# A change to a kernel

A Trainium2 kernel in raw Bass. Each change is traced through the code before it is run; then its result is given, and at the end why.

## The inputs

From the reference program:

~~~python
D_MODEL = 1024
BATCH = 1
SEQ = 256
DEPTH = 1
HEAD_DIM = 64
BLK = 128
A_GROUPS = ((128, 1), (512, 4), (2048, 16))
A_HEADS = 4
B_Q_HEADS = 8
B_KV_HEADS = 2
B_WINDOW = 128
C_HEADS = 4
N_BRANCH = 3
NUM_BUCKETS = 32
MAX_DISTANCE = max(w for w, _ in A_GROUPS)
D_FF = 4 * D_MODEL
CONV_WIDTH = 3
EPS = 1e-6
A_WIDTH = A_HEADS * HEAD_DIM
B_WIDTH = B_Q_HEADS * HEAD_DIM
C_WIDTH = C_HEADS * HEAD_DIM
B_GROUP = B_Q_HEADS // B_KV_HEADS
N_A_GROUP_HEADS = len(A_GROUPS) * A_HEADS
N_BIAS_HEADS = N_A_GROUP_HEADS + B_Q_HEADS
A_QKV_COLS = 3 * N_A_GROUP_HEADS * HEAD_DIM
B_Q_COLS = B_WIDTH
B_KV_COLS = 2 * B_KV_HEADS * HEAD_DIM
C_QKV_COLS = 3 * C_WIDTH
GATE_COLS = N_BRANCH * D_MODEL
OFF_B_Q = A_QKV_COLS
OFF_B_KV = OFF_B_Q + B_Q_COLS
OFF_C = OFF_B_KV + B_KV_COLS
OFF_GATE = OFF_C + C_QKV_COLS
IN_COLS = OFF_GATE + GATE_COLS
SCALE = HEAD_DIM ** -0.5
DEPTH_2 = 2
NA_HEADS = 8
GQA_Q_HEADS = 8
GQA_KV_HEADS = 2
GRID_W = 64
NA_WIN_ROWS = 8
NA_WIN_COLS = 16
def setup_inputs(seed=0):
    out = dict(first_inputs(seed))
    for name, value in second_inputs(seed + 1).items():
        if name != "x":
            out[name + "_2"] = value
    return out
def setup_inputs(seed=0):
    import zlib
    import numpy as np
    out = dict(_drawn_inputs(seed))
    spreads = {}
    factors = {'sinks': 4.972,
     'conv_b': 3.249,
     'norm_mix_2': 8.0,
     'gate_bias_2': 8.0,
     'qk_norm_2': 8.0,
     'na_rpb_2': 6.713,
     'swa_sink_2': 8.0,
     'norm_ffn_2': 8.0}
    for name, (base, spread) in spreads.items():
        noise = np.random.default_rng([zlib.crc32(name.encode()), seed]).standard_normal(out[name].shape)
        drawn = base * np.exp(spread * noise) if base else spread * noise
        out[name] = __import__('jax').numpy.asarray(drawn.astype(out[name].dtype))
    for name, factor in factors.items():
        out[name] = (out[name] * factor).astype(out[name].dtype)
    return out
~~~

## The kernel

This version passes the check below. Parts that the changes do not touch are left out, as marked.

~~~python
from contextlib import ExitStack, contextmanager
from itertools import product as product_of, zip_longest
import numpy as np
import concourse.bass as bass
from concourse import mybir
F32 = mybir.dt.float32
F32R = mybir.dt.float32r
BF16 = mybir.dt.bfloat16
U32 = mybir.dt.uint32
ACT = mybir.ActivationFunctionType
ALU = mybir.AluOpType
AX = mybir.AxisListType
P = 128
D = 1024
S = 256
TT = S // P
KC = D // P
HD = 64
# ... lines 19 to 21 left out
LOWEST = -3.0e38
GC = 256
GW = KC * GC
HW = GW // 2
HC = KC // 2
SLOTS = 3
IN_QKV, IN_GATE, BR, WO = 15, 12, 4, 4
FF_BLOCKS = 32
TOK_1 = (6, 7, 8, 14)
G_GATE = IN_QKV
G_BR = IN_QKV + IN_GATE
G_WO = G_BR + BR
G_FF = G_WO + WO
G_LAYER = G_FF + FF_BLOCKS + FF_BLOCKS // 2
L_PROJ, L_GATE, L_PQ = 9, 8, 8
LG_GATE = L_PROJ
LG_BR = LG_GATE + L_GATE
LG_WO = LG_BR + BR
# ... lines 40 to 45 stand in the diff
F_BODY = 6
assert L_HALVES % SLOTS == 0 and F_BODY % SLOTS == 0
A_H, A_G, B_H, C_H = 4, 3, 8, 4
NB_BUCKETS = 32
BANDS_PARTS = 5
BANDS_PART = (A_H * A_G + B_H) * S // BANDS_PARTS
WO_ORDER = [(0, 0), (1, 0), (0, 1), (1, 1)] + [(g, h) for g in range(2, WO) for h in range(2)]
WO_HALVES = [2 * g + h for g, h in WO_ORDER]
NQ = 8
QK_HEADS = 3 * NQ + 2
QKW = QK_HEADS * HD
EARLY = 2
ROWS = 4
GRID_W = 64
RPB_R, RPB_C = 15, 31
RPB_PAD = 2 * GRID_W - 1
NA_KK = 6
PH = 8
# ... lines 64 to 78 left out
C_ID, C_BM, C_NB, C_NA, C_SW, C_COS, C_SIN, C_IOTA, C_END = np.cumsum(
    [0, P, S, S, GRID_W, TT * S, TT * 32, TT * 32, TOPK]).tolist()
P_G1, P_G2, P_BG, P_CV, P_SK, P_POST, P_FPOST, P_END = np.cumsum(
    [0, KC, KC, 24, FF_BLOCKS * 8, B_H, D, D]).tolist()
Q_G, Q_BG, Q_SK, Q_QKN, Q_GF, Q_KEYS, Q_END = np.cumsum(
    [0, KC, 16, NQ, QKW, D, 2 * NKEY]).tolist()
# ... lines 85 to 105 left out
        before = self.base + self.n
# ... lines 107 to 113 left out
def build(nc, x_in, wstream, consts, bands, par1, par2, rpb, experts, out):
    ctx = ExitStack()
    with ctx:
# ... lines 117 to 122 left out
        FH, FL = sb("feat_hi", [P, KC, S], F32R), sb("feat_lo", [P, KC, S], F32R)
        W = sb("weights", [P, SLOTS, HW])
        WH, WL = sb("weights_hi", [P, SLOTS, HW], F32R), sb("weights_lo", [P, SLOTS, HW], F32R)
        FGH, FGL = sb("ff_gated_hi", [P, 2, S], F32R), sb("ff_gated_lo", [P, 2, S], F32R)
        CONST = sb("consts", [P, C_END])
        PAR = sb("params", [P, max(P_END, Q_END)])
# ... lines 129 to 134 left out
        ps = ctx.enter_context(nc.psum_tensor("ps", [P, 8 * 512], F32))
        na_rows = nc.dram_tensor("na_rows", [LAYERS, P, NQ, NA_KK * GRID_W], F32).ap()
        def carve(region, at, *shape):
            n = int(np.prod(shape))
# ... lines 139 to 145 left out
        before = CONST[:, C_BM:C_BM + S]
# ... lines 147 to 152 left out
        MT, w0 = carve(work, w0, KC, S)
        Y, w0 = carve(work, w0, TT, D)
        GT, w0 = carve(work, w0, 24, S)
# ... lines 156 to 171 left out
        QK, b0 = carve(arena, b0, TT, QKW)
        qkT, b0 = carve(arena, b0, QK_HEADS // 2, S)
        va, b0 = carve(arena, b0, TT, NQ * HD)
        vb, b0 = carve(arena, b0, TT, P)
# ... lines 176 to 200 left out
        HELD, _ = carve(arena, c0, len(PQ_HELD), HW)
        junk = HN
        def bank(b, n=1):
            return ps[:, b * 512:(b + n) * 512]
# ... lines 205 to 209 left out
        half_done, squares1 = sem("half_done"), sem("squares1")
# ... lines 211 to 215 left out
        lproj_taken = sem("layer_proj_taken")
# ... lines 217 to 243 left out
        class Norm:
            def __init__(self, name):
# ... lines 246 to 252 left out
                self.hT = sem(name + "_hT")
        n_attn, n_post, n_ffn, n_fpost = Norm("n_attn"), Norm("n_post"), Norm("n_ffn"), Norm("n_fpost")
        n_mix, n_peer = Norm("n_mix"), Norm("n_peer")
        def root_table(col):
            nc.scalar.activation(SMALL[:, col:col + 1], ident[:, 0:1], ACT.Sqrt)
        EARLY_D = (WO - 1) * GC
# ... lines 259 to 263 left out
        def norm_act(act, nm, src, l, ready=None, between=None, rows=False, first=0, one=None):
# ... lines 265 to 275 left out
            if rows:
                act.wait_ge(nm.rstd, l + 1)
                nc.scalar.activation(HN[:, 1, :], X[:, 1, :], ACT.Copy, scale=rstd[:, 1:2]).then_inc(nm.hn, 1)
# ... lines 279 to 291 left out
        def norm_dve_pre(dve, nm, l, gain_fm, gain_tok, first=None, at=0, split=None):
# ... lines 293 to 301 left out
            for b in range(4):
                dve.wait_ge(nm.hi, 4 * l + b + 1)
                if gain_fm is None:
                    ins = nc.vector.tensor_tensor(two(FL, b), bank(b), two(FH, b), ALU.subtract)
# ... lines 306 to 309 left out
                ins.then_inc(nm.hT, 1)
# ... lines 311 to 313 left out
        def norm_act_hi(act, nm, l, gain_fm, first=None, at=0):
            if first is not None:
                split_hi(act, first, at)
            for b in range(4):
                act.wait_ge(nm.xp, 4 * l + b + 1)
                if gain_fm is None:
                    ins = nc.scalar.activation(two(FH, b), bank(b), ACT.Copy)
                else:
                    for c in (2 * b, 2 * b + 1):
                        ins = nc.scalar.activation(FH[:, c, :], ps[:, c * S:(c + 1) * S], ACT.Copy, scale=gain_fm[:, c:c + 1])
# ... lines 324 to 327 left out
        def keep_warm(pe, turns, b=4):
            with pe.Fori(0, turns):
                for _ in range(4):
                    nc.tensor.matmul(bank(b), ZERO[:, 0:P], ZERO[:, :], start=True, stop=True)
# ... lines 332 to 354 left out
        def held(n):
            q = (n - L_HALF) % L_HALVES - 2 * LG_PQ
            return q - PQ_HELD[0] if n >= L_HALF and q in PQ_HELD else None
        def raw(n):
            return W[:, n % SLOTS, :] if held(n) is None else HELD[:, held(n), :]
        def split_hi(act, n, at=0):
            per = 0 if isinstance(at, int) else at.landed
            base = 0 if isinstance(at, int) else at.halves
            if held(n) is None:
                late = HELD_TURNS if n > L_HALF + 2 * LG_PQ + PQ_HELD[-1] else 0
# ... lines 365 to 367 left out
            if n >= SLOTS:
                act.wait_ge(half_done, base + n - SLOTS + 1)
            nc.scalar.activation(WH[:, n % SLOTS, :], raw(n), ACT.Copy).then_inc(w_hi, 1)
        def split_lo(dve, n, at=0):
            base = 0 if isinstance(at, int) else at.halves
            dve.wait_ge(w_hi, base + n + 1)
            nc.vector.tensor_tensor(WL[:, n % SLOTS, :], raw(n), WH[:, n % SLOTS, :], ALU.subtract).then_inc(w_lo, 1)
        def split_pe(pe, n, at=0):
            base = 0 if isinstance(at, int) else at.halves
            pe.wait_ge(w_lo, base + n + 1)
            return WH[:, n % SLOTS, :], WL[:, n % SLOTS, :]
        class At:
            def __init__(self, i, halves, held_turns=0):
                self.layer, self.halves, self.landed = i, i * halves, i * (16 * (halves // SLOTS - held_turns))
        def product(out, stat, mov, start, stop):
            nc.tensor.matmul(out, stat[0], mov[0], start=start, stop=False)
            nc.tensor.matmul(out, stat[0], mov[1], start=False, stop=False)
            return nc.tensor.matmul(out, stat[1], mov[0], start=False, stop=stop)
        def cols(pair, at, n):
            return tuple(x[:, at:at + n] for x in pair)
        def feat(c, at, n):
            return FH[:, c, at:at + n], FL[:, c, at:at + n]
        def group_fm(pe, g, b, at=0, parts=(range(KC),), also=None, done=0):
            for h in range(2):
                w = split_pe(pe, 2 * g + h, at)
                for j, chunks in enumerate(parts):
                    if j == 0 and h < done:
                        continue
                    for c in chunks:
                        if also and h == 0:
                            also(c)
                        ins = product(ps[:, (b + j) * 512 + h * S:(b + j) * 512 + (h + 1) * S], cols(w, c * P, P), feat(c, 0, S),
                                      c == chunks[0], c == chunks[-1])
                ins.then_inc(half_done, 1)
        def half_fm(pe, n, b, h, at=0):
            w = split_pe(pe, n, at)
            for c in range(KC):
                ins = product(ps[:, b * 512 + h * S:b * 512 + (h + 1) * S], cols(w, c * P, P), feat(c, 0, S), c == 0, c == KC - 1)
            ins.then_inc(half_done, 1)
        def half_tok(pe, n, b, h, at=0, also=None):
            if h == 0:
                nc.tensor.matmul(bank(b), ZERO[:, 0:P], ZERO[:, :], start=True, stop=False)
            w = split_pe(pe, n, at)
            for t in range(TT):
                for c in range(h * HC, (h + 1) * HC):
                    if also and t == 0:
                        also(c)
                    ins = product(ps[:, b * 512 + t * GC:b * 512 + (t + 1) * GC], feat(c, t * P, P), cols(w, c % HC * GC, GC),
                                  False, c == KC - 1 and t == TT - 1)
            ins.then_inc(half_done, 1)
# ... lines 418 to 423 stand in the diff
                self.pTr, self.pTt = pTr, pTt
                self.batches, self.fills = len(batches), fills
                self.lows = 0
                for b in batches:
                    b.turns = turns_of(b)
                    self.lows += len(b.turns) - 1
                    b.low = self.lows
        class Batch:
            def __init__(self, at, fill, rows, width, q, col, kind, bias=None, sink=None):
                self.at, self.fill, self.rows, self.width, self.q, self.col = at, fill, rows, width, q, col
                self.kind, self.bias, self.sink = kind, bias, sink
                self.n = len(rows)
                self.wide = width + (sink is not None)
                self.blocks = self.n * width // P
                self.copies = -(-self.blocks // 4)
                self.fills = self.copies + 1
                self.values = fill + self.copies
                self.turn = at % 2
                self.behind_heads = False
                self.L = LG[self.turn][:, 0:self.n * self.wide].rearrange("p (n w) -> p n w", n=self.n)
                self.ps = ps[:, 0:self.n * width].rearrange("p (n w) -> p n w", n=self.n)
        def turns_of(b):
# ... lines 446 to 452 left out
            for side in product_of((0, HD), repeat=4):
                first = [x for x in places if side[x[1] // 512] == x[0]]
                turns = [t for t in (first, [x for x in places if side[x[1] // 512] != x[0]]) if t]
                halves = [[[x for x in t if x[0] == p] for p in (0, HD)] for t in turns]
                plans.append((sum(max(len(low), len(high)) for low, high in halves), len(halves), halves))
# ... lines 458 to 486 left out
        def values_pe(pe, A, b, l=0):
            per = b.width // P
            pe.wait_ge(A.pTt, l * A.fills + b.fill + b.copies)
            out = bank(4 + b.values % 2)
# ... lines 491 to 495 left out
        def logits_dve(dve, ch, A, b, l=0):
# ... lines 497 to 499 left out
            src, dst, bias = b.ps, b.L[:, :, 0:b.width], b.bias
            if len(bias.shape) == 3 and bias.shape[1] != b.n:
                src = ps[:, 0:b.n * b.width].rearrange("p (n w) -> p n w", n=bias.shape[1])
                dst = LG[b.turn][:, 0:b.n * b.width].rearrange("p (n w) -> p n w", n=bias.shape[1])
            ch.link(nc.vector.scalar_tensor_tensor(out=dst, in0=src, scalar=SCALE, in1=bias,
                                                   op0=ALU.mult, op1=ALU.add))
            nc.vector.tensor_reduce(negm[b.turn][:, 0:b.n], b.L, AX.X, ALU.max, negate=True).then_inc(A.logits, 1)
        def probs_act(act, A, b, half, l=0):
            if half == 0:
                act.wait_ge(A.logits, l * A.batches + b.at + 1)
            for r in range(half * b.n // 2, (half + 1) * b.n // 2):
                ins = nc.scalar.activation(b.L[:, r, :], b.L[:, r, :], ACT.Exp, bias=negm[b.turn][:, r:r + 1],
# ... lines 512 to 518 left out
        def heads_dve(dve, ch, A, b, l=0):
            n = b.values
            dve.wait_ge(A.pTr, l * A.fills + n + 1)
            dst, src = O[:, b.q, b.col:b.col + b.n * HD], bank(4 + n % 2)[:, 0:b.n * HD]
# ... lines 523 to 556 left out
        def heads_parts(eng, A, fill, l, fills):
            for f in fills:
                n = fill + f
                src = bank(6 + f if f < EARLY else 4 + n % 2)
                if eng is nc.scalar:
                    eng.wait_ge(A.pTr, l * A.fills + n + 1)
                    nc.scalar.activation(two(FH, f), src, ACT.Copy).then_inc(heads_hi, 1)
# ... lines 564 to 566 left out
        def turn_heads(pe, A, fill, l, fills):
            tiles = [O[:, t, c * P:(c + 1) * P] for c in range(KC) for t in range(TT)]
# ... lines 569 to 583 left out
        def first_branch(pe, n, b, h, chunks, at):
            w = split_pe(pe, n, at)
            for c in chunks:
                product(ps[:, b * 512 + h * S:b * 512 + (h + 1) * S], cols(w, c * P, P), feat(c, 0, S), c == chunks[0], c == chunks[-1])
        def branches_pe(pe, A, fill, g0, parts, l=0, at=0):
# ... lines 589 to 592 left out
            for g in range(BR):
                if g >= 2:
                    pe.wait_ge(br_taken, g - 1 if isinstance(at, int) else l * BR + BR + g - 1)
                group_fm(pe, g0 + g, 3 * (g % 2), at, parts=parts, done=(2, 1, 0, 0)[g])
        def merge_act(act, A, fill, g0, l=0, at=0):
# ... lines 598 to 601 left out
            act.wait_ge(half_done, (0 if isinstance(at, int) else at.halves) + last + 1)
            for g in range(BR):
# ... lines 604 to 606 left out
                nc.scalar.activation(two(FH, g), two(MT, g), ACT.Copy).then_inc(mt_hi, 1)
        def merge_dve(dve, ch, A, fill, g0, n_br, gates, l=0, at=0):
# ... lines 609 to 611 left out
            def merge(g):
                base = 0 if isinstance(at, int) else at.halves
                dve.wait_ge(half_done, base + 2 * (g0 + g) + 2)
# ... lines 615 to 649 left out
        def wo_pe(pe, gates, g0, l=0, at=0, turned=None):
            done = 0 if isinstance(at, int) else l * BR + BR
            for n, (g, h) in enumerate(WO_ORDER):
                if g < 2:
                    pe.wait_ge(*gates)
                elif h == 0:
                    pe.wait_ge(wo_taken, g - 1 if isinstance(at, int) else l * (WO - 1) + WO + g - 1)
                half_tok(pe, 2 * g0 + n, 5 if turned and g == WO - 1 else 6 + g % 2, h, at,
                         also=(lambda c: c % 2 or pe.wait_ge(mt_lo, done + c // 2 + 1)) if g == 0 else None)
# ... lines 659 to 679 left out
        for h in (0, 2):
            add1(rows=rows_a((h, h + 1), 1), width=3 * S, q=1, col=h * HD, kind="softmax",
                 bias=a_blocks[:, 3 * h:3 * h + 6, :])
        for q in range(TT):
# ... lines 684 to 686 left out
            add1(rows=rows, width=(q + 1) * P, q=q, col=A_H * HD, kind="softmax",
                 bias=biasB[:, :, (1 - q) * P:S], sink=PAR[:, P_SK:P_SK + B_H])
# ... lines 689 to 712 left out
        for kind in range(2):
            for q in range(TT):
                rows = []
                for h in range(NQ):
                    if kind == 0:
                        c, k, part = h // 2, 4 + h // 2, h % 2
                        vals = [va[:, t, h * HD:(h + 1) * HD] for t in range(TT)]
                    else:
                        c, k, part = 8 + h % 4, 12, h // 4
                        vals = [vb[:, t, HD * part:HD * (part + 1)] for t in range(TT)]
                    rows.append(([(half(qkT, c, part, slice(q * P, (q + 1) * P)), half(qkT, k, part, slice(0, S)))], vals))
                if kind == 0:
                    bias, sink = naB[:, :, (2 - 2 * q) * GRID_W:(2 - 2 * q) * GRID_W + S], None
                else:
                    bias = view(CONST[:, C_SW + q * S:C_SW + q * S + S], [0, NQ], [1, S])
                    sink = PAR[:, Q_SK:Q_SK + NQ]
                batches2.append(Batch(len(batches2), sum(QK_FILLS) + sum(b.fills for b in batches2), rows=rows, width=S, q=q,
                                      col=kind * NQ * HD, kind="softmax", bias=bias, sink=sink))
# ... lines 731 to 734 left out
        order2 = ["G"] * (L_PROJ - 2) + [("Q", 0, range(0, 2)), "G", ("Q", 0, range(2, 4)), "G",
# ... lines 736 to 738 left out
        assert order2.count("G") == L_PROJ + L_GATE
        N2 = L_PROJ + L_GATE + L_PQ
        block = ctx.enter_context(nc.Block())
        @block.sync
        def _(sp):
# ... lines 744 to 753 left out
            whole = (L_HALF - SLOTS) // SLOTS
# ... lines 755 to 758 left out
            for n in range(SLOTS + whole * SLOTS, HALVES):
                l, local = divmod(n - L_HALF, L_HALVES)
                if held(n) is not None:
                    continue
                if n >= L_HALF + L_HALVES and local < SLOTS:
# ... lines 764 to 769 left out
        def _(pool):
            nc.gpsimd.memset(ZERO[:, :], 0.0)
            nc.gpsimd.memset(lbase, 0.0).then_inc(zeroed, 1)
            for l in range(LAYERS):
                for r in range(2):
                    for h in range(NQ):
                        pool.wait_ge(half_done, F_HALF + 2 + 2 * ((l * 2 + r) * NQ + h))
# ... lines 777 to 780 left out
            for l in range(LAYERS):
                wait_alone(pool, qk_normed, l + 1, pool_passed)
                q4 = QK[:, :, 2 * NQ * HD:].rearrange("p t (h s d) -> p t h s d", s=2, d=32)
# ... lines 784 to 793 left out
                for e, q in enumerate(PQ_HELD):
                    nc.gpsimd.dma_start(HELD[:, e, :], wstream[L_HALF + l * L_HALVES + 2 * LG_PQ + q]).then_inc(held_landed[e], 16)
# ... lines 796 to 817 left out
        def _(pe):
# ... lines 819 to 825 left out
            for what in order1:
                if what == "G":
# ... lines 828 to 830 left out
                    if g == 11:
                        b = (6 + g % 2) * 512
                        for h in range(2):
                            w = split_pe(pe, 2 * g + h)
                            for t in range(h * TT + 1 - h):
                                for c in range(KC):
                                    out = ps[:, b:b + S] if h == 0 else ps[:, b + S + t * P:b + S + (t + 1) * P]
                                    k = feat(c, 0, S) if h == 0 else feat(c, t * P, P)
                                    stat, mov = (cols(w, c * P, P), k) if h == 0 else (k, cols(w, c * P, P))
                                    ins = product(out, stat, mov, c == 0, c == KC - 1)
                            ins.then_inc(half_done, 1)
                    elif token_major:
                        group_tok(pe, g, 6 + g % 2)
                    else:
                        group_fm(pe, g, 6 + g % 2, also=(lambda c: c % 2 or pe.wait_ge(n_attn.hT, c // 2 + 1)) if g == 0 else None)
# ... lines 846 to 862 left out
            def down(n, at, gated, last):
                for j in range(2):
                    pe.wait_ge(ff_gated, gated + j + 1)
                    w = split_pe(pe, n + j, at)
                    for t in range(TT):
                        for h in range(2):
                            ins = product(bank(2 * t + h), cols((FGH[:, j, :], FGL[:, j, :]), t * P, P), cols(w, h * 512, 512),
                                          False, last and j == 1)
                    ins.then_inc(half_done, 1)
            for j in range(2):
                group_fm(pe, G_FF + j, 6 + j, also=(lambda c: c % 2 or pe.wait_ge(n_ffn.hT, c // 2 + 1)) if j == 0 else None)
            for b in range(4):
                nc.tensor.matmul(bank(b), ZERO[:, 0:P], ZERO[:, :], start=True, stop=False)
            with pe.Fori(0, FF_BLOCKS // 2 - 1) as i:
                at = At(i, F_BODY)
                for j in range(2):
                    pe.wait_ge(ff_conv, i * 2 + j + 1)
                    group_fm(pe, G_FF + 2 + j, 6 + j, at)
                down(F_HALF + 8, at, i * 2, False)
            down(L_HALF - 2, 0, FF_BLOCKS - 2, True)
            keep_warm(pe, 6)
            for l in range(LAYERS):
                at = At(l, L_HALVES, HELD_TURNS)
                keep_warm(pe, 5)
                norm_pe(pe, n_mix, l)
# ... lines 888 to 897 stand in the diff
                        h0, h1 = QK_PARTS[part]
                        pe.wait_ge(qk_ready, l * 3 + 2 * part + 1)
                        transposes_pe(pe, AT2, qk_fill[part], [QK[:, t, c * P:(c + 1) * P] for c in range(h0 // 2, h1 // 2) for t in range(TT)],
                                      l, what[2])
                    elif what[0] == "S":
                        part = what[1].at // TT
                        pe.wait_ge(lpT_taken, l * L_FILLS + qk_fill[part] + QK_FILLS[part])
                        scores_pe(pe, AT2, what[1], l)
                    elif what[0] == "T":
                        pe.wait_ge(lproj_taken, l * N2 + L_PROJ)
                        probs_pe(pe, AT2, what[1], what[2], l)
                    elif what[0] == "O":
                        early_heads_pe(pe, AT2, what[1], (lproj_taken, l * N2 + L_PROJ + L_GATE), l)
                    elif what[0] == "P":
                        early_branch_pe(pe, AT2, what[1], G_LAYER + LG_BR, PARTS2[0], l, at)
                    else:
                        values_pe(pe, AT2, what[1], l)
                branches_pe(pe, AT2, fill_o2, G_LAYER + LG_BR, PARTS2, l, at)
                wo_pe(pe, (lproj_taken, l * N2 + L_PROJ + L_GATE), G_LAYER + LG_WO, l, at, turned=n_peer)
                def key_scores(h):
                    pe.wait_ge(lproj_taken, l * N2 + L_PROJ + L_GATE + h + 1)
                    if h >= 2:
                        pe.wait_ge(sc_ready, l * PH + h - 1)
                    for t in range(TT):
                        for s in range(2):
                            ins = nc.tensor.matmul(ps[:, (4 + h % 2) * 512 + (t * 2 + s) * NKEY:(4 + h % 2) * 512 + (t * 2 + s + 1) * NKEY],
                                                   pqT[:, 2 * (h % 3) + s, t * P:(t + 1) * P],
                                                   PAR[:, Q_KEYS + s * NKEY:Q_KEYS + (s + 1) * NKEY], start=True, stop=True)
                    ins.then_inc(sc_done, 1)
                def first_part(part, chunks):
                    for c in chunks:
                        ins = product(ps[:, (6 + part) * 512:(6 + part) * 512 + S], cols(parts[part], c * P, P), feat(c, 0, S), c == 0, c == KC - 1)
                    return ins
                def pq_free(j):
                    if j >= 2:
                        pe.wait_ge(lproj_taken, l * N2 + L_PROJ + L_GATE + j - 1)
                def key_score(b, at, t, part):
                    return nc.tensor.matmul(ps[:, b * 512 + at * NKEY:b * 512 + (at + 1) * NKEY], pqT[:, part, t * P:(t + 1) * P],
                                            PAR[:, Q_KEYS + part * NKEY:Q_KEYS + (part + 1) * NKEY], start=True, stop=True)
                pe.wait_ge(n_peer.hT, l * 4 + 2)
                parts = [split_pe(pe, L_HALF + 2 * LG_PQ, at)]
                first_part(0, range(HC))
                turned_pe(pe, n_peer, l, 3)
                parts.append(split_pe(pe, L_HALF + 2 * LG_PQ + 1, at))
                first_part(1, range(HC))
                pe.wait_ge(n_peer.hT, l * 4 + 3)
                for part in range(2):
                    first_part(part, range(4, 6))
                pe.wait_ge(n_peer.hT, l * 4 + 4)
                for part in range(2):
                    first_part(part, range(6, 8)).then_inc(half_done, 1)
                pe.wait_ge(first_query, l + 1)
                key_score(4, 0, 0, 0).then_inc(first_scored, 1)
                pe.wait_ge(lproj_taken, l * N2 + L_PROJ + L_GATE + 1)
# ... lines 952 to 955 left out
                for j in range(1, PQ_FIRST):
                    pq_free(j)
                    group_fm(pe, G_LAYER + LG_PQ + j, pq_bank(j), at)
# ... lines 959 to 961 left out
                def slot(t, use, r):
                    pe.wait_ge(diag_ready, use * RING + r + 1)
                    for h in range(2):
                        ins = nc.tensor.matmul(bank(2 * t + h), DIAG[:, r, :], ring[:, r, D + h * 512:D + (h + 1) * 512],
                                               start=False, stop=False)
                    ins.then_inc(slot_used[r], 1)
                def opened(t):
                    for h in range(2):
                        nc.tensor.matmul(bank(2 * t + h), ZERO[:, 0:P], ZERO[:, :], start=True, stop=False)
                def closed(t):
                    for h in range(2):
                        ins = nc.tensor.matmul(bank(2 * t + h), ZERO[:, 0:P], ZERO[:, :], start=False, stop=True)
                    ins.then_inc(acc_ready, 1)
                opened(0)
                for k in range(PH):
                    j = PQ_FIRST + k
                    for c in range(PASSES):
                        for r in range(RING):
# ... lines 980 to 982 left out
                            if r == 3 and j < PH:
                                if c == 0:
                                    pq_free(j)
                                half_fm(pe, G_LAYER * 2 + 2 * (LG_PQ + j) + c, pq_bank(j), c, at)
# ... lines 987 to 994 left out
        def _(act):
            act.dma_start(X[:, 1, :], x_in[P:S, :]).then_inc(x1_loaded, 16)
            act.dma_start(PAR[:, 0:P_POST], par1[:, 0:P_POST]).then_inc(gains1_loaded, 16)
# ... lines 998 to 1005 left out
            nc.scalar.activation(HN[:, 1, :], X[:, 1, :], ACT.Copy, scale=rstd[:, 1:2]).then_inc(n_attn.hn, 1)
            act.wait_ge(gains1_loaded, 16)
            norm_act_hi(act, n_attn, 0, PAR[:, P_G1:P_G1 + KC], first=0)
            def load1(g):
# ... lines 1010 to 1014 left out
                elif g == 10:
                    act.dma_start(PAR[:, P_POST:P_END], par1[:, P_POST:P_END]).then_inc(par1_loaded, 16)
            def take1(g):
                act.wait_ge(half_done, 2 * g + 2)
                src = bank(6 + g % 2)
                t2 = src.rearrange("p (t n) -> p t n", t=TT)
                if g < 3:
                    ins = nc.scalar.activation(aqT[:, 2 * g:2 * g + 2, :], t2, ACT.Copy)
                elif g < 6:
                    ins = nc.scalar.activation(akT[:, 2 * g - 6:2 * g - 4, :], t2, ACT.Copy)
                elif g < 9:
                    ins = nc.scalar.activation(av[:, :, (g - 6) * GC:(g - 5) * GC], t2, ACT.Copy)
                elif g < 11:
                    ins = nc.scalar.activation(bqT[:, 2 * (g - 9):2 * (g - 8), :], t2, ACT.Copy)
                elif g == 11:
                    nc.scalar.activation(bkT, src[:, 0:S], ACT.Copy)
                    ins = nc.scalar.activation(bv, src[:, S:2 * S].rearrange("p (t n) -> p t n", t=TT), ACT.Copy)
                elif g < 15:
                    ins = nc.scalar.activation((cqT, ckT, cv)[g - 12], t2, ACT.Copy)
                else:
                    for j in range(2):
                        f = 2 * (g - G_GATE) + j
                        ins = nc.scalar.activation(GT[:, f, :], t2[:, j, :], ACT.Identity, bias=PAR[:, P_BG + f:P_BG + f + 1])
                ins.then_inc(proj_taken, 1)
            def gates_act(count, taken):
                act.wait_ge(*taken)
                gt = GT[:, 0:count, :].rearrange("p f n -> p (f n)")
# ... lines 1042 to 1061 left out
            gates_act(3 * KC, (proj_taken, IN_QKV + IN_GATE))
            merge_act(act, AT1, fill_o1, G_BR)
            for n in range(2 * G_WO, 2 * (G_WO + WO)):
                split_hi(act, n + SLOTS)
            root_table(300)
            squares_act(act, unnormed, (wo_taken, WO - 1))
            act.wait_ge(wo_taken, WO)
            norm_act(act, n_post, unnormed, 0, first=EARLY_D)
            norm_act(act, n_ffn, stream, 0, ready=0, rows=True)
            norm_act_hi(act, n_ffn, 0, PAR[:, P_G2:P_G2 + KC])
            def ff_init_act(j, cvw, done):
                act.wait_ge(half_done, done)
                for gv in range(2):
                    ins = nc.scalar.activation(ffacc[:, j, gv, :], bank(6 + j)[:, gv * S:(gv + 1) * S], ACT.Identity,
                                               scale=cvw(gv, 2), bias=cvw(gv, 3))
# ... lines 1077 to 1080 left out
            def static_taps(n):
                return lambda gv, k: PAR[:, P_CV + n * 8 + gv * 4 + k:P_CV + n * 8 + gv * 4 + k + 1]
# ... lines 1083 to 1090 left out
            with act.Fori(0, FF_BLOCKS // 2 - 1) as i:
                at = At(i, F_BODY)
                split_hi(act, F_HALF + 6, at)
                for j in range(2):
                    def taps(gv, k):
                        return PAR[:, bass.ds(i * 16 + (P_CV + 16 + j * 8 + gv * 4 + k), 1)]
                    split_hi(act, F_HALF + 7 + 2 * j, at)
                    act.wait_ge(ff_prod, i * 2 + j + 1)
                    ff_init_act(j, taps, at.halves + F_HALF + 6 + 2 * j)
                    split_hi(act, F_HALF + 8 + 2 * j, at)
                    ff_gelu_act(i * 2 + 2 + j, j)
                split_hi(act, F_HALF + 11, at)
            root_table(301)
            act.wait_ge(half_done, L_HALF)
            norm_act(act, n_fpost, ff_result, 0, between=lambda: act.wait_ge(ff_gained, 1), one=ff_squared)
            act.wait_ge(na_stored, LAYERS * 2 * NQ * 16)
            for l in range(LAYERS):
                at = At(l, L_HALVES, HELD_TURNS)
                def load():
                    act.dma_start(PAR[:, 0:Q_SK], par2[l, :, 0:Q_SK]).then_inc(gains2_loaded, 16)
                    act.dma_start(PAR[:, Q_SK:Q_END], par2[l, :, Q_SK:Q_END]).then_inc(par2_loaded, 16)
                    act.dma_start(naB, na_rows[l]).then_inc(na_loaded, 16)
                root_table(302)
                norm_act(act, n_mix, stream, l, ready=l * 3 + TT, between=load, rows=True)
# ... lines 1115 to 1134 stand in the diff
                            act.wait_ge(lproj_taken, l * N2 + last + 1)
                            nc.scalar.activation(qksq[part], QK[:, :, h0 * HD:h1 * HD], ACT.Square).then_inc(qksq_ready, 1)
                        elif g == last + 1:
                            act.wait_ge(qkvar_ready, l * 2 + part + 1)
                            nc.scalar.activation(hrstd[part], hssq[part], ACT.Sqrt).then_inc(qkstd_ready, 1)
                g, due = 0, []
                for what in order2:
                    if what == "G":
                        split_hi(act, L_HALF + 2 * g + SLOTS, at)
                        if due:
                            probs_act(act, AT2, *due.pop(0), l)
                        split_hi(act, L_HALF + 2 * g + 1 + SLOTS, at)
                        take2(g)
                        g += 1
                    elif what[0] == "S":
                        due += [(what[1], 0), (what[1], 1)]
                    elif what[0] == "O":
                        heads_parts(nc.scalar, AT2, what[1].fill + what[1].fills, l, range(EARLY))
                gates_act(2 * KC, (lproj_taken, l * N2 + L_PROJ + L_GATE))
                merge_act(act, AT2, fill_o2, G_LAYER + LG_BR, l, at)
                wo_halves = at.halves + L_HALF + 2 * LG_WO
                for n in range(2 * WO - 2):
                    split_hi(act, L_HALF + 2 * LG_WO + n + SLOTS, at)
                    if n == 3:
                        root_table(303)
                for b in range(4):
                    if b in (0, 2):
                        act.wait_ge(half_done, wo_halves + 2 * WO - 1 + b // 2)
                    act.wait_ge(n_peer.xp, 4 * l + b + 1)
                    nc.scalar.activation(two(FH, b), bank(b), ACT.Copy).then_inc(n_peer.hi, 1)
                    if b == 1:
                        split_hi(act, L_HALF + 2 * LG_PQ + 1, at)
                split_hi(act, L_HALF + 2 * LG_PQ + 2, at)
                def gate_exp(k, t):
                    act.wait_ge(topd_ready, l * ROUTES + k + 1)
                    nc.scalar.activation(topv, topv, ACT.Exp, scale=rstd[:, t:t + 1], bias=topneg, accum_out=esum).then_inc(texp_ready, 1)
                def take_scores(h):
                    act.wait_ge(sc_done, l * PH + h + 1)
                    for t in range(TT):
                        ins = nc.scalar.activation(SC[:, h if t else PH + h % 3, :, :].rearrange("p s n -> p (s n)"),
                                                   bank(4 + h % 2)[:, t * 2 * NKEY:(t + 1) * 2 * NKEY], ACT.Copy)
                    ins.then_inc(sc_ready, 1)
                def take_query(j):
                    act.wait_ge(half_done, at.halves + L_HALF + 2 * (LG_PQ + j) + 2)
                    nc.scalar.activation(pqT[:, 2 * (j % 3):2 * (j % 3) + 2, :], bank(pq_bank(j)).rearrange("p (t n) -> p t n", t=TT),
                                         ACT.Copy).then_inc(lproj_taken, 1)
                def hi_query(q):
                    if q < 2 * L_PQ:
                        split_hi(act, L_HALF + 2 * LG_PQ + q, at)
                def take_first(part):
                    act.wait_ge(half_done, at.halves + L_HALF + 2 * LG_PQ + part + 1)
                    nc.scalar.activation(pqT[:, part, :], bank(6 + part)[:, 0:S], ACT.Copy).then_inc(lproj_taken if part else first_query, 1)
# ... lines 1187 to 1190 left out
                nc.scalar.activation(SC[:, 0, :, :].rearrange("p s n -> p (s n)"), bank(3)[:, 0:2 * NKEY], ACT.Copy).then_inc(sc_ready, 1)
# ... lines 1192 to 1207 left out
                def step_act(t, k, b, mixed=None):
                    act.wait_ge(gates_ready, l * ROUTES + k + 1)
                    for c in range(PASSES):
                        for r in range(RING):
# ... lines 1212 to 1215 left out
                            nc.scalar.activation(gw8[:, r:r + 1], ga[:, r:r + 1], ACT.Copy,
                                                 scale=GWT[:, b, c * RING + r:c * RING + r + 1]).then_inc(w_ready, 1)
                            act.wait_ge(w_ready, pick)
                            nc.scalar.activation(DIAG[:, r, :], ident, ACT.Copy, scale=gw8[:, r:r + 1]).then_inc(diag_ready, 1)
# ... lines 1220 to 1238 left out
        def _(dve):
# ... lines 1240 to 1244 left out
            norm_dve_pre(dve, n_attn, 0, PAR[:, P_G1:P_G1 + KC], None, first=0)
# ... lines 1246 to 1277 left out
            for g in range(WO):
                for n in range(2 * (G_WO + g) + SLOTS, 2 * (G_WO + g) + SLOTS + 2):
                    split_lo(dve, n)
                dve.wait_ge(half_done, 2 * G_WO + wo_done(g))
                nc.vector.tensor_copy(Y[:, :, g * GC:(g + 1) * GC], bank(6 + g % 2).rearrange("p (t n) -> p t n", t=TT)).then_inc(wo_taken, 1)
                dve.wait_ge(wo_taken, g + 1)
                ch.step(nc.vector.tensor_tensor(YG[:, :, g * GC:(g + 1) * GC], Y[:, :, g * GC:(g + 1) * GC],
                                                view(PAR[:, P_POST + g * GC:P_POST + (g + 1) * GC], [0, TT], [1, GC]), ALU.mult))
            norm_dve_post(dve, ch, n_post, YG, split=TT)
            dve.wait_ge(x_ready, TT)
            norm_dve_pre(dve, n_ffn, 0, PAR[:, P_G2:P_G2 + KC], None)
            def ff_conv_dve(blk, j, taps):
                dve.wait_ge(ff_init, blk + 1)
                for back, k in ((1, 1), (2, 0)):
                    for gv in range(2):
                        acc = ffacc[:, j, gv, back:S]
                        ins = nc.vector.scalar_tensor_tensor(out=acc, in0=bank(6 + j)[:, gv * S:(gv + 1) * S - back], scalar=taps(gv, k),
# ... lines 1295 to 1308 left out
            def static_taps(n):
                return lambda gv, k: PAR[:, P_CV + n * 8 + gv * 4 + k:P_CV + n * 8 + gv * 4 + k + 1]
# ... lines 1311 to 1319 left out
            with ch.loop(FF_BLOCKS // 2 - 1, 4) as i:
# ... lines 1321 to 1330 left out
                for j in range(2):
                    dve.wait_ge(half_done, at.halves + F_HALF + 9 + j)
                    ff_parts_dve(i * 2 + 2 + j, j)
            dve.wait_ge(half_done, L_HALF)
            nc.vector.tensor_tensor(Y[:, 1, :], ff_result(1), PAR[:, P_FPOST:P_FPOST + D], ALU.mult).then_inc(ff_gained, 1)
# ... lines 1336 to 1341 left out
            for l in range(LAYERS):
# ... lines 1343 to 1395 left out
                def lower(b):
                    dve.wait_ge(n_peer.hi, 4 * l + b + 1)
                    nc.vector.tensor_tensor(two(FL, b), bank(b), two(FH, b), ALU.subtract).then_inc(n_peer.hT, 1)
                for g in range(WO):
# ... lines 1400 to 1405 left out
                    dve.wait_ge(half_done, at.halves + L_HALF + 2 * LG_WO + wo_done(g))
                    dst = X[:, :, g * GC:(g + 1) * GC]
                    ins = nc.vector.tensor_tensor(dst, dst, bank(6 + g % 2 if g < WO - 1 else 5).rearrange("p (t n) -> p t n", t=TT), ALU.add)
                    if g < WO - 1:
                        ins.then_inc(wo_taken, 1)
                        dve.wait_ge(wo_taken, l * (WO - 1) + WO + g + 1)
# ... lines 1412 to 1414 left out
                    nc.vector.tensor_tensor(HN[:, :, g * GC:(g + 1) * GC], dst,
                                            view(PAR[:, Q_GF + g * GC:Q_GF + (g + 1) * GC], [0, TT], [1, GC]), ALU.mult).then_inc(n_peer.hn, 1)
# ... lines 1417 to 1480 left out
                def lo_query(q):
                    if q < 2 * L_PQ:
                        split_lo(dve, L_HALF + 2 * LG_PQ + q, at)
                ch.sync()
                rc = Chain(dve, route_step)
                HALF = TOPK // 2
                def first_key(j):
                    vals = bank(4 + j)[:, 0:NKEY]
                    rc.link(nc.vector.max(sv[:, j, 0:HALF], vals))
                    rc.link(nc.vector.max_index(si[:, j, 0:HALF], sv[:, j, 0:HALF], vals))
                def second_key(j):
                    rest = SC[:, PH, j, :]
                    nc.vector.match_replace(rest, sv[:, j, 0:HALF], bank(4 + j)[:, 0:NKEY], LOWEST).then_inc(first_taken, 1)
# ... lines 1494 to 1499 left out
                def pick_rows(at, keys_n, shift, out0, free=None):
                    n, wide = HALF, HALF * keys_n
# ... lines 1502 to 1504 left out
                    eqs = [(j, eq[:, 0:wide].rearrange("p (k a) -> p k a", a=keys_n)) for j, eq in enumerate((eqA, eqB))]
# ... lines 1506 to 1556 left out
                def step_dve(t, k, b, uses, mixed=None):
                    rc = Chain(dve, route_step)
                    pairs = paired(rc, k + 1, 1 - b, min((k + 1) // PH, TT - 1) if isinstance(k, int) else t, l * PICKED + k * TOPK + 1)
                    for c in range(PASSES):
                        use = uses + c
                        if c:
                            if t == 0:
                                wait_alone(dve, sc_ready, l * PH + min(k + 3, PH), dve_passed)
                            halves = keyed(rc, k + 2)
                        for r in range(RING):
# ... lines 1567 to 1571 left out
                            elif r % 2 == 0:
                                halves[r // 2]()
# ... lines 1574 to 1610 left out
def t5_bucket(dist):
    exact = NB_BUCKETS // 2
    nf = np.maximum(dist, 1).astype(np.float32)
    large = exact + (np.log(nf / np.float32(exact)) / np.float32(np.log(2048 / exact)) * np.float32(NB_BUCKETS - exact)).astype(np.int32)
    return np.where(dist < exact, dist, np.minimum(large, NB_BUCKETS - 1))
def shape_constants():
    f = np.float32
    c = np.zeros((P, C_END), f)
    c[:, C_ID:C_ID + P] = np.eye(P, dtype=f)
    q = np.arange(P)
    b = np.ones((P, S), f)
    b[:, P:] = q[None, :] < q[:, None]
    c[:, C_BM:C_BM + S] = b
    c[:, C_NB:C_NB + S] = 1 - b
    col = q % GRID_W
    cs = np.clip(col - 8, 0, GRID_W - 16)
    kc = np.arange(GRID_W)
    c[:, C_NA:C_NA + GRID_W] = np.where((kc[None] >= cs[:, None]) & (kc[None] < cs[:, None] + 16), 0, NEG)
    inv = f(10000.0) ** (-np.arange(32, dtype=f) / f(32))
    for t in range(TT):
        pos = q + t * P
        c[:, C_SW + t * S:C_SW + (t + 1) * S] = np.where(np.abs(pos[:, None] - np.arange(S)[None]) <= 128, 0, NEG)
        ang = pos.astype(f)[:, None] * inv[None]
        c[:, C_COS + t * 32:C_COS + (t + 1) * 32] = np.cos(ang)
        c[:, C_SIN + t * 32:C_SIN + (t + 1) * 32] = np.sin(ang)
    c[:, C_IOTA:C_IOTA + TOPK] = np.arange(TOPK, dtype=f)
    return c
def bias_rows():
    dist = P + np.arange(P)[:, None] - np.arange(S)[None, :]
    rows = []
    for step, limit in ((1, 128), (4, 512), (16, 2048), (1, 127)):
# ... lines 1642 to 1653 stand in the diff
    return np.broadcast_to(v.reshape(1, -1), (P, v.size))
def lay_out(i):
    cat = np.concatenate
    pairs = [0, 4, 1, 5, 2, 6, 3, 7]
    w = i["w_in"][0]
    bq = w[:, 2304:2816].reshape(D, 8, HD)[:, pairs].reshape(D, 512)
    w = cat([w[:, :2304], bq, w[:, 2816:]], 1)
    groups = [pack(w, TOK_1), pack(cat([i["w_br_a"][0], i["w_br_b"][0], i["w_br_c"][0]], 0)), pack(i["w_out"][0], range(WO))[WO_HALVES]]
    up = pack(i["w_up"][0].reshape(D, 2, FF_BLOCKS, P).transpose(0, 2, 1, 3).reshape(D, 2 * FF_BLOCKS * P))
    dn = i["w_down"][0].reshape(FF_BLOCKS, P, D)
    ff = [up[0:4]]
    for k in range(1, FF_BLOCKS // 2):
        ff += [up[4 * k:4 * k + 4], dn[2 * k - 2:2 * k]]
    groups += ff + [dn[-2:]]
    par2, rpb = [], []
    for l in range(LAYERS):
# ... lines 1670 to 1676 stand in the diff
        par2.append(cat([by_feature(i["norm_mix_2"][l]), by_feature(i["gate_bias_2"][l].reshape(-1)), rows_on_all(i["swa_sink_2"][l]),
                         rows_on_all(qkn), rows_on_all(i["norm_ffn_2"][l]),
                         i["peer_sub_keys_2"][l].transpose(2, 0, 1).reshape(P, 2 * NKEY)], 1))
        padded = np.pad(i["na_rpb_2"][l], ((0, 0), (0, 0), (GRID_W - 16, GRID_W - 16)))
        rpb.append(np.broadcast_to(padded[:, :, None, :], (NQ, RPB_R, GRID_W, RPB_PAD)))
    cw = i["conv_w"][0].reshape(3, 2, FF_BLOCKS, P)
    cb = i["conv_b"][0].reshape(1, 2, FF_BLOCKS, P)
    taps = cat([cw, cb], 0).transpose(3, 2, 1, 0).reshape(P, FF_BLOCKS * 8)
    par1 = cat([by_feature(i["attn_pre_norm"][0]), by_feature(i["ffn_pre_norm"][0]), by_feature(i["b_gate"][0].reshape(-1)), taps,
                rows_on_all(i["sinks"][0]), rows_on_all(i["attn_post_norm"][0]), rows_on_all(i["ffn_post_norm"][0])], 1)
    table = np.pad(i["rel_bias"], ((0, 1), (0, 0)), constant_values=NEG)
    kinds = bias_rows()
    bias = [table[kinds[gi], gi * A_H + h] for h in range(A_H) for gi in range(A_G)]
    bias += [table[kinds[A_G], A_G * A_H + h] for h in range(B_H)]
    return {
        "x": i["x"][0], "wstream": cat(groups, 0), "consts": shape_constants(), "bias": np.stack(bias, 1).reshape(P, -1),
        "par1": par1, "par2": np.stack(par2), "rpb": np.stack(rpb),
        "experts": cat([i["peer_down_2"].reshape(-1, D), i["peer_up_2"].reshape(-1, D)], 1),
    }
def kernel(**inputs):
# ... lines 1697 to 1699 left out
    laid = lay_out({k: np.asarray(v) for k, v in inputs.items()})
    arrays, args = {}, []
    for name, a in laid.items():
        arrays["in_" + name] = np.ascontiguousarray(a, dtype=np.float32)
# ... lines 1704 to 1706 left out
    return run(nc, [arrays], core_ids=[0]).results[0]["result"].reshape(1, S, D)
~~~

## The check

Each version is built for the chip and then run in the instruction-level simulator with its race detector on. The run must end, and the outputs must be finite and agree with the reference within bounds. A version can fail by a data race, a semaphore race, a deadlock, NaN or inf, wrong values, a read of memory that it has not written, or a refusal by the build. The simulator fills memory that was never written with NaN and refuses most reads of bytes that still belong to an earlier tile. The race detector takes semaphore waits and drains, with what follows from them, as order. Queue order serves between TensorE's matmuls and transposes, except in the row-tile case below; on another engine it does not order a compute instruction's write after an earlier compute instruction's read, whatever the distance. It also counts as data races, when nothing orders them, two engines on one PSUM bank and 32-partition quadrant, reads included; two matmuls from different row tiles of one tiling mode into one bank and quadrant; and two Pool instructions in which different Q7 cores both read or both write the same 16 partitions, the cores being counted from each operand's start partition. A wait on an engine's compute instruction covers its earlier compute instructions. Most reads of SBUF or PSUM bytes last written under another tensor's name are refused, padding included.

## Change 1, to the kernel above

~~~diff
--- before.py
+++ after.py
@@ -40,6 +40,8 @@
 LG_PQ = LG_WO + WO
 L_GROUPS = LG_PQ + L_PQ
 LAYERS = 2
+WIDE = 6
+WIDE_BANKS = (6, 0, 2)
 GROUPS = G_LAYER + LAYERS * L_GROUPS
 HALVES, L_HALVES = 2 * GROUPS, 2 * L_GROUPS
 F_HALF, L_HALF = 2 * G_FF, 2 * G_LAYER
@@ -418,6 +420,15 @@
         def group_tok(pe, g, b, at=0, also=None):
             for h in range(2):
                 half_tok(pe, 2 * g + h, b, h, at, also)
+        def pair_tok(pe, n, b, at, also=None):
+            for i in range(4):
+                w = split_pe(pe, n + i, at)
+                if also:
+                    also(i)
+                for t in range(TT):
+                    for c in (2 * i, 2 * i + 1):
+                        ins = product(bank(b + t), feat(c, t * P, P), cols(w, c % 2 * 2 * GC, 2 * GC), c == 0, c == KC - 1)
+                ins.then_inc(half_done, 1)
         class Attn:
             def __init__(self, low, scores, logits, probs, pTr, pTt, batches, fills):
                 self.low, self.scores, self.logits, self.probs = low, scores, logits, probs
@@ -888,10 +899,12 @@
                 g = 0
                 for what in order2:
                     if what == "G":
-                        if g >= 2:
-                            pe.wait_ge(lproj_taken, l * N2 + g - 1)
-                        (group_tok if g < L_PROJ else group_fm)(pe, G_LAYER + g, 6 + g % 2, at, also=(
-                            lambda c: c % 2 or pe.wait_ge(n_mix.hT, l * 4 + c // 2 + 1)) if g == 0 else None)
+                        if g >= WIDE:
+                            pe.wait_ge(lproj_taken, l * N2 + (2 if g < WIDE + 2 else g - 1))
+                            (group_tok if g < L_PROJ else group_fm)(pe, G_LAYER + g, 6 + g % 2, at)
+                        elif g % 2 == 0:
+                            pair_tok(pe, L_HALF + 2 * g, WIDE_BANKS[g // 2], at,
+                                     (lambda i: pe.wait_ge(n_mix.hT, l * 4 + i + 1)) if g == 0 else None)
                         g += 1
                     elif what[0] == "Q":
                         part = what[1]
@@ -1115,20 +1128,23 @@
                 act.wait_ge(gains2_loaded, l * 16 + 16)
                 norm_act_hi(act, n_mix, l, PAR[:, Q_G:Q_G + KC], first=L_HALF, at=at)
                 def take2(g):
-                    act.wait_ge(half_done, at.halves + L_HALF + 2 * g + 2)
-                    t2 = bank(6 + g % 2).rearrange("p (t n) -> p t n", t=TT)
-                    if g < 6:
-                        ins = nc.scalar.activation(QK[:, :, g * GC:(g + 1) * GC], t2, ACT.Copy)
-                    elif g == 6:
-                        nc.scalar.activation(QK[:, :, 6 * GC:6 * GC + P], t2[:, :, 0:P], ACT.Copy)
-                        ins = nc.scalar.activation(vb, t2[:, :, P:2 * P], ACT.Copy)
-                    elif g < 9:
-                        ins = nc.scalar.activation(va[:, :, (g - 7) * GC:(g - 6) * GC], t2, ACT.Copy)
-                    else:
-                        for j in range(2):
-                            f = 2 * (g - L_PROJ) + j
-                            ins = nc.scalar.activation(GT[:, f, :], t2[:, j, :], ACT.Identity, bias=PAR[:, Q_BG + f:Q_BG + f + 1])
-                    ins.then_inc(lproj_taken, 1)
+                    if g >= WIDE:
+                        act.wait_ge(half_done, at.halves + L_HALF + 2 * g + 2)
+                        t2 = bank(6 + g % 2).rearrange("p (t n) -> p t n", t=TT)
+                        if g == 6:
+                            nc.scalar.activation(QK[:, :, 6 * GC:6 * GC + P], t2[:, :, 0:P], ACT.Copy)
+                            ins = nc.scalar.activation(vb, t2[:, :, P:2 * P], ACT.Copy)
+                        elif g < 9:
+                            ins = nc.scalar.activation(va[:, :, (g - 7) * GC:(g - 6) * GC], t2, ACT.Copy)
+                        else:
+                            for j in range(2):
+                                f = 2 * (g - L_PROJ) + j
+                                ins = nc.scalar.activation(GT[:, f, :], t2[:, j, :], ACT.Identity, bias=PAR[:, Q_BG + f:Q_BG + f + 1])
+                        ins.then_inc(lproj_taken, 1)
+                    elif g % 2:
+                        act.wait_ge(half_done, at.halves + L_HALF + 2 * g + 2)
+                        nc.scalar.activation(QK[:, :, (g - 1) * GC:(g + 1) * GC], bank(WIDE_BANKS[g // 2], 2).rearrange("p (t n) -> p t n", t=TT),
+                                             ACT.Copy).then_inc(lproj_taken, 2)
                     for part, last in enumerate((3, 6)):
                         h0, h1 = QK_PARTS[part]
                         if g == last:
@@ -1642,12 +1658,13 @@
         ok = (dist >= 0) & (dist <= limit) & (dist % step == 0)
         rows.append(np.where(ok, t5_bucket(dist), NB_BUCKETS))
     return rows
-def pack(w, tok=()):
+def pack(w, tok=(), wide=0):
     n = w.shape[1] // GC
+    by_pairs = w[:, :wide * GC].reshape(4, 2, P, wide // 2, 2 * GC).transpose(3, 0, 2, 1, 4).reshape(wide, 2, P, HW)
     w = w.reshape(KC, P, n, GC)
     by_features = w.reshape(KC, P, n, 2, P).transpose(2, 3, 1, 0, 4).reshape(n, 2, P, HW)
     by_chunks = w.reshape(2, HC, P, n, GC).transpose(3, 0, 2, 1, 4).reshape(n, 2, P, HW)
-    return np.stack([(by_chunks if g in tok else by_features)[g] for g in range(n)]).reshape(2 * n, P, HW)
+    return np.stack([(by_pairs if g < wide else by_chunks if g in tok else by_features)[g] for g in range(n)]).reshape(2 * n, P, HW)
 def by_feature(v):
     return v.reshape(-1, P).T
 def rows_on_all(v):
@@ -1670,7 +1687,7 @@
         w = i["w_in_2"][l]
         qb = w[:, 1536:2048].reshape(D, 8, HD)[:, pairs].reshape(D, 512)
         w = cat([w[:, 0:1024], qb, w[:, 2048:2304], w[:, 1024:1536], w[:, 2304:]], 1)
-        groups += [pack(w, range(L_PROJ)), pack(cat([i["w_branch_na_2"][l], i["w_branch_swa_2"][l]], 0)), pack(i["w_out_2"][l], range(WO))[WO_HALVES],
+        groups += [pack(w, range(L_PROJ), WIDE), pack(cat([i["w_branch_na_2"][l], i["w_branch_swa_2"][l]], 0)), pack(i["w_out_2"][l], range(WO))[WO_HALVES],
                    pack(i["peer_query_2"][l])]
         n = i["qk_norm_2"][l]
         qkn = cat([np.broadcast_to(n[j], (c, HD)).reshape(-1) for j, c in ((0, 8), (1, 8), (2, 8), (3, 2))])
~~~

### Trace

1. The diff, hunk by hunk.
 - Constants WIDE = 6 and WIDE_BANKS = (6, 0, 2).
 - New `pair_tok`: four weight halves, two full PSUM banks, `half_done` once per half.
 - PE loop of the second layers: groups 0..5 go in pairs to banks 6/7, 0/1, 2/3; the `lproj_taken` waits go for g 2 to 5 and change for g 6 and 7.
 - `take2`: one two-bank ACT copy per pair into QK, with `lproj_taken` +2.
 - `pack`: a `by_pairs` layout for the first `wide` groups; `lay_out` passes WIDE.

2. Weight layout. GW = 8*256 = 2048 and HW = 1024. `w[:, :1536].reshape(4, 2, P, 3, 512)` splits row 1024 as (i, chunk parity, p) and the columns as (pair, 512). The transpose (3,0,2,1,4) gives (pair, i, p, parity, 512), and the reshape to (6, 2, P, 1024) puts pair k, piece i at flat half 4k+i. `pair_tok(pe, L_HALF + 2 * g, ...)` reads n+i with g = 2k, which is 4k+i. The stationary operand is feature chunk c in (2i, 2i+1), the moving one `c % 2 * 512`, 512 wide. First trip: i=0, c=0,1 at 0 and 512. Last: i=3, c=6,7. Rows match chunks.

3. Do the other `pack` calls survive wide = 0? `w[:, :0]` has size 0. Reshaped to (4,2,P,0,512), all dims explicit, then to (0,2,P,1024), it stays size 0. `g < 0` is never true, so it is never indexed. All these inputs have 1024 rows, as the existing KC*P reshape demands. Closed.

4. Accumulation. For t=0 the output is bank(b), for t=1 bank(b+1), each 512 fp32 wide, exactly one bank. `c == 0` gives start on the first of the three matmuls of `product`, and c == 7 gives stop on the last. The clear of bank b+1 does not touch bank b. No other matmul enters these banks between pieces. The old path used a zeroing matmul because two groups shared one bank; that need is gone here. The c order stays 0..7.

5. Feature readiness. `also(i)` waits `n_mix.hT >= 4l+i+1` before chunks 2i, 2i+1. Norm step b produces FH and FL for chunks 2b, 2b+1 and increments hT after FL, which itself waited on `hi`. So both halves of both chunks are covered. Pairs 1 and 2 run after hT 4l+4 on the same PE queue.

6. Banks 0..3 are also where the norm's transposes are read. May pair 1 (banks 0,1) overwrite them early? PE has already waited hT >= 4l+4, which covers DVE's reads; each DVE read waited on `hi`, which covers ACT's reads of the same bank. Pair 2 on banks 2,3 is covered the same way. Closed.

7. Bank 7 is now written with piece 0 instead of with group 1. Its earlier readers are the FF conv readers (l=0) or the query copies of the previous layer (l=1). PE waits `w_lo` and hT 4l+1 first; ACT's part of hT follows its earlier reads and DVE's increment follows DVE's. The old zeroing of bank 6 had even less in front of it. Covered.

8. `half_done` counts, relative to the layer: pair 0 gives 1..4, pair 1 gives 5..8, pair 2 gives 9..12, one per half as before. `take2(1)` waits 4, `take2(3)` waits 8, `take2(5)` waits 12. Each follows the last piece of both banks, since matmuls complete in program order.

9. Could ring slots deadlock? At the first G, ACT splits halves 3 and 4, waiting half_done 1 and 2; `take2(0)` now waits nothing. At the second G it splits 5 and 6 (waits 3, 4), then `take2(1)`. PE piece 3 needs half 3, whose split needs only piece 0 done. Middle: halves 7..10 need done 5..8. Pair 2 needs 8..11; half 11 needs done 9, and ACT reaches it after `take2(3)` (done 8). PE waits on no take between pairs. The `qkvar_ready` wait sits in `take2(4)`, after 11 and 12 have been split; it needs DVE after `qksq_ready` of `take2(3)`. DVE's order there is in lines left out; no printed line closes a cycle.

10. `lproj_taken`: `take2(1)` makes 2, `take2(3)` 4, `take2(5)` 6, `take2(6)` 7, `take2(7)` 8. The square wait at g=3 wants last+1 = 4, met; at g=6 it wants 7, met. The total to the gates is 6+3+8 = 17, and 25 with the queries = N2, so layer 1's offset holds.

11. PE waits for g >= 6. g=6 writes bank 6 and waits 2, so pair 0 is copied. g=7 writes bank 7 and waits 2, likewise enough. g=8 writes bank 6 and waits 7: group 6 taken. g=9 waits 8 for bank 7. Each closes.

12. The score batches write ps columns 0..2047, banks 0..3. Is ACT's read of banks 2,3 in `take2(5)` ordered before the first of them? The transposes' `qk_ready` leads back only to `take2(4)`, so that chain alone would not do. But `order2` prints seven G, `("Q", 0, range(0, 2))`, G, `("Q", 0, range(2, 4))`, G before anything left out. That last G is g=8, whose wait for 7 covers `take2(6)` and, on ACT's completion, `take2(5)`. PE issues the scores later. Closed by this line.

13. Do the transposes or values meet the wide banks? Fills shown use `4 + n % 2`, and early heads use `6 + f` after all projections are taken. Pair banks are not touched in that window.

14. ACT's copy: `bank(b, 2)` is 1024 columns as (2, 512); destination `QK[:, :, (g-1)*GC:(g+1)*GC]` is [P, 2, 512]: g=1 columns 0..511, g=3 512..1023, g=5 1024..1535. Group 6 continues at 1536. The Trainium skill's advanced engine details allow reading several PSUM banks in one instruction, and an fp32 source at a bank start is aligned. Banks 6,7 end at column 4096, in bounds. PE meanwhile writes 0/1 or 2/3, not the pair being read.

15. `.then_inc(lproj_taken, 2)` on a compute instruction is new. The Trainium skill's overview says compute semaphores increment by 1, beside DMA's 16. Whether a 2 is refused is not settled by a printed line. Only ACT increments this semaphore in these steps, so no wait can be met by another party. This is the residual doubt.

16. Weighing: layout, accumulation, banks and counts close. The riskiest new access is pair 2's PSUM read of banks 2,3 against the first scores, closed by g=8's wait for `l * N2 + 7`. What is left is the step of 2 and DVE's unseen order. The forecast is a pass.

Verdict before the run: it passes the check (chance of passing: 85 in 100).

### Result

The version passed the check. It also gave the right result on a Trainium2 chip.

## Why change 1 passed

A near version deadlocked:

~~~text
DeadlockException: Deadlock detected!
simulate(): machine quiescent with 52 timeline(s) still parked — deadlock:
  core 0 I-12398: parked on SemWait { wait: SyncWait { sync_type: semaphore, id: 162, ant_name: Some("qkstd_ready"), wait_mode: sem_ge_imm, wait_value: Some(1), wait_reg: None }, receive_overhead_ns: 7 }
  core 0 I-129: parked on SemWait { wait: SyncWait { sync_type: semaphore, id: 118, ant_name: Some("w_lo"), wait_mode: sem_ge_imm, wait_value: Some(180), wait_reg: None }, receive_overhead_ns: 0 }
[cut]
~~~

From that version to this one:

~~~diff
--- before.py
+++ after.py
@@ -1129,21 +1129,21 @@
                 norm_act_hi(act, n_mix, l, PAR[:, Q_G:Q_G + KC], first=L_HALF, at=at)
                 def take2(g):
-                    if g < WIDE and g % 2 == 0:
-                        return
-                    act.wait_ge(half_done, at.halves + L_HALF + 2 * g + 2)
-                    t2 = bank(6 + g % 2).rearrange("p (t n) -> p t n", t=TT)
-                    if g < WIDE:
-                        ins = nc.scalar.activation(QK[:, :, (g - 1) * GC:(g + 1) * GC],
-                                                   bank(WIDE_BANKS[g // 2], 2).rearrange("p (t n) -> p t n", t=TT), ACT.Copy)
-                    elif g == 6:
-                        nc.scalar.activation(QK[:, :, 6 * GC:6 * GC + P], t2[:, :, 0:P], ACT.Copy)
-                        ins = nc.scalar.activation(vb, t2[:, :, P:2 * P], ACT.Copy)
-                    elif g < 9:
-                        ins = nc.scalar.activation(va[:, :, (g - 7) * GC:(g - 6) * GC], t2, ACT.Copy)
-                    else:
-                        for j in range(2):
-                            f = 2 * (g - L_PROJ) + j
-                            ins = nc.scalar.activation(GT[:, f, :], t2[:, j, :], ACT.Identity, bias=PAR[:, Q_BG + f:Q_BG + f + 1])
-                    ins.then_inc(lproj_taken, 2 if g < WIDE else 1)
+                    if g >= WIDE:
+                        act.wait_ge(half_done, at.halves + L_HALF + 2 * g + 2)
+                        t2 = bank(6 + g % 2).rearrange("p (t n) -> p t n", t=TT)
+                        if g == 6:
+                            nc.scalar.activation(QK[:, :, 6 * GC:6 * GC + P], t2[:, :, 0:P], ACT.Copy)
+                            ins = nc.scalar.activation(vb, t2[:, :, P:2 * P], ACT.Copy)
+                        elif g < 9:
+                            ins = nc.scalar.activation(va[:, :, (g - 7) * GC:(g - 6) * GC], t2, ACT.Copy)
+                        else:
+                            for j in range(2):
+                                f = 2 * (g - L_PROJ) + j
+                                ins = nc.scalar.activation(GT[:, f, :], t2[:, j, :], ACT.Identity, bias=PAR[:, Q_BG + f:Q_BG + f + 1])
+                        ins.then_inc(lproj_taken, 1)
+                    elif g % 2:
+                        act.wait_ge(half_done, at.halves + L_HALF + 2 * g + 2)
+                        nc.scalar.activation(QK[:, :, (g - 1) * GC:(g + 1) * GC], bank(WIDE_BANKS[g // 2], 2).rearrange("p (t n) -> p t n", t=TT),
+                                             ACT.Copy).then_inc(lproj_taken, 2)
                     for part, last in enumerate((3, 6)):
                         h0, h1 = QK_PARTS[part]
~~~

The easiest place to break is `take2` at g = 4. Its group has no copy of its own: pair 2 is copied at g = 5. The same call still owes the head-norm work of part 0, because `for part, last in enumerate((3, 6))` with last = 3 reaches `elif g == last + 1` at g = 4. There ACT waits `qkvar_ready` and runs the Sqrt ending in `.then_inc(qkstd_ready, 1)`. The passing version puts only the copies under `if g >= WIDE` and `elif g % 2`, so the part loop runs for every g.

The near version began with `if g < WIDE and g % 2 == 0:` and `return`. That skipped the loop at g = 4, so part 0's Sqrt was never issued. The message shows a wait on `qkstd_ready` for 1, likely DVE's. The value of the other parked wait, `w_lo` for 180, is also the one that `split_pe` waits for on PE: L_HALF = 2 * 83 = 166, so 180 is n + 1 for n = L_HALF + 13, the second half of group 6 in layer 0. Likely DVE stood at `qkstd_ready` ahead of that split. Part 1's Sqrt in `take2(7)` also increments `qkstd_ready`, but `take2(7)` first waits for group 7's `half_done`, and PE is parked at group 6. The rule comes from the code and the message: a wait parks for ever when the increment it needs is never issued and every later one stands behind the parked work.

The bank reuse also holds: the last printed G before the cut in `order2`, g = 8, waits for 7 before any scores.

The trace in hindsight. The forecast was right. Step 9 came nearest to the deciding point: it put "The `qkvar_ready` wait" in `take2(4)` and found the splits ahead of it clear. It never said that the Sqrt survives only because the part loop stands outside the branches, and it left DVE's order to lines left out.

Step 14 is false in "PE meanwhile writes 0/1 or 2/3": while ACT copies pair 2 from banks 2 and 3, PE's next projection is group 6 into bank 6. The conclusion that PE avoids the pair being read still stands.

The result settles two doubts: `.then_inc(lproj_taken, 2)` on an ACT instruction is accepted and works on the chip, and DVE's unseen order closes no cycle.

To carry over. When groups are merged so that some calls of a per-group helper have no copy left, check what else the helper does at those indices, and that each semaphore increment there is still issued.
